# A change to a kernel

A Trainium2 kernel in Tile. Each change is traced through the code before it is run; then its result is given, and at the end why.

## The inputs

From the reference program:

~~~python
D_MODEL = 1024
BATCH = 1
SEQ = 256
DEPTH = 2
CHUNK = 128
N_SGU_GROUPS = 8
SGU_WIDTH = D_MODEL
SGU_GROUP = SGU_WIDTH // N_SGU_GROUPS
DIFF_HEAD_DIM = 64
N_DIFF_HEADS = D_MODEL // (2 * DIFF_HEAD_DIM)
DIFF_QK_WIDTH = N_DIFF_HEADS * 2 * DIFF_HEAD_DIM
DIFF_V_WIDTH = N_DIFF_HEADS * 2 * DIFF_HEAD_DIM
Q_BLOCK = 128
ROPE_THETA = 10000.0
N_BRANCH = 2
IN_WIDTH = 2 * SGU_WIDTH + 2 * DIFF_QK_WIDTH + DIFF_V_WIDTH + N_BRANCH * D_MODEL
SPLITS = [SGU_WIDTH, 2 * SGU_WIDTH, 2 * SGU_WIDTH + DIFF_QK_WIDTH,
          2 * SGU_WIDTH + 2 * DIFF_QK_WIDTH,
          2 * SGU_WIDTH + 2 * DIFF_QK_WIDTH + DIFF_V_WIDTH]
D_FF = 2816
ALPHA = (2.0 * DEPTH) ** 0.25
BETA = (8.0 * DEPTH) ** -0.25
LN_EPS = 1e-5
kernel_name = "hybrid_sgu_diffattn_macaron_deepnorm"
_drawn_inputs = setup_inputs
def setup_inputs(seed: int = 0) -> dict:
    key = jax.random.key(seed)
    ks = jax.random.split(key, 20)
    f32 = jnp.float32
    nrm = lambda k, shape, s: jax.random.normal(k, shape, f32) * s
    x = jax.random.normal(ks[0], (BATCH, SEQ, D_MODEL), f32)
    w_in = nrm(ks[1], (DEPTH, D_MODEL, IN_WIDTH), D_MODEL ** -0.5)
    gate_b = nrm(ks[2], (DEPTH, N_BRANCH, D_MODEL), 0.02)
    sgu_ln_g = 1.0 + nrm(ks[3], (DEPTH, SGU_WIDTH), 0.02)
    sgu_ln_b = nrm(ks[4], (DEPTH, SGU_WIDTH), 0.02)
    sgu_w = nrm(ks[5], (DEPTH, N_SGU_GROUPS, CHUNK, CHUNK), CHUNK ** -0.5)
    sgu_b = 1.0 + nrm(ks[6], (DEPTH, N_SGU_GROUPS, CHUNK), 0.02)
    lam = nrm(ks[7], (DEPTH, 4, DIFF_HEAD_DIM), 0.1)
    diff_ln_g = 1.0 + nrm(ks[8], (DEPTH, 2 * DIFF_HEAD_DIM), 0.02)
    w_branch = jnp.concatenate([
        nrm(ks[9], (DEPTH, 1, SGU_WIDTH, D_MODEL), BETA * SGU_WIDTH ** -0.5),
        nrm(ks[10], (DEPTH, 1, DIFF_V_WIDTH, D_MODEL), BETA * DIFF_V_WIDTH ** -0.5)], axis=1)
    w_out = nrm(ks[11], (DEPTH, D_MODEL, D_MODEL), BETA * D_MODEL ** -0.5)
    ffn_w1 = nrm(ks[12], (DEPTH, 2, D_MODEL, D_FF), D_MODEL ** -0.5)
    ffn_w3 = nrm(ks[13], (DEPTH, 2, D_MODEL, D_FF), D_MODEL ** -0.5)
    ffn_w2 = nrm(ks[14], (DEPTH, 2, D_FF, D_MODEL), BETA * D_FF ** -0.5)
    ln_g = 1.0 + nrm(ks[15], (DEPTH, 3, D_MODEL), 0.02)
    ln_b = nrm(ks[16], (DEPTH, 3, D_MODEL), 0.02)
    return {"x": x, "w_in": w_in, "gate_b": gate_b, "sgu_ln_g": sgu_ln_g,
            "sgu_ln_b": sgu_ln_b, "sgu_w": sgu_w, "sgu_b": sgu_b, "lam": lam,
            "diff_ln_g": diff_ln_g, "w_branch": w_branch, "w_out": w_out,
            "ffn_w1": ffn_w1, "ffn_w3": ffn_w3, "ffn_w2": ffn_w2,
            "ln_g": ln_g, "ln_b": ln_b}
def setup_inputs(seed=0):
    import zlib
    import numpy as np
    out = dict(_drawn_inputs(seed))
    spreads = {}
    factors = {'gate_b': 8.0,
     'sgu_ln_g': 161.768,
     'sgu_ln_b': 161.522,
     'sgu_b': 96.049,
     'lam': 3.78,
     'diff_ln_g': 33.259}
    for name, (base, spread) in spreads.items():
        noise = np.random.default_rng([zlib.crc32(name.encode()), seed]).standard_normal(out[name].shape)
        drawn = base * np.exp(spread * noise) if base else spread * noise
        out[name] = __import__('jax').numpy.asarray(drawn.astype(out[name].dtype))
    for name, factor in factors.items():
        out[name] = (out[name] * factor).astype(out[name].dtype)
    return out
~~~

## The kernel

This version passes the check below.

~~~python
import math
from contextlib import ExitStack, contextmanager, nullcontext
import numpy as np
import concourse.bass as bass
import concourse.tile as tile
from concourse import mybir
from concourse._compat import with_exitstack
from concourse.masks import make_causal_mask, make_identity
F32 = mybir.dt.float32
F32R = mybir.dt.float32r
BF16 = mybir.dt.bfloat16
I32 = mybir.dt.int32
U16 = mybir.dt.uint16
AF = mybir.ActivationFunctionType
ALU = mybir.AluOpType
AX = mybir.AxisListType
P = 128
D = 1024
T = 256
NT = T // P
KT = D // P
DEPTH = 2
DFF = 2816
FT = DFF // P
NB = 5
FB = 4 * NB
FA = FB - 4
HEADS = 8
HD = 64
GROUPS = 8
ALPHA = (2.0 * DEPTH) ** 0.25
EPS = 1e-5
CH = 2048
HC = CH // 2
NEG = -1e30
ROPE_THETA = 10000.0
STEP = 1000
WARM = 37
BIG = 3e38
RAW, HL = 4, 8
RSQRT_START = -554050368.0
def lambda_init(layer):
    return 0.8 - 0.6 * math.exp(-0.3 * layer)
@with_exitstack
def trunk(ctx, tc, x, xT, w13a, w13b, w2, wb, wqk, wa, wbr, wo, gateb, sgug, sgub, sguwT, sgubias, lam, diffg,
          lng, lnb, lngT, lnbT, cosT, sinT, out):
    nc = tc.nc
    V, A, G, PE = nc.vector, nc.scalar, nc.gpsimd, nc.tensor
    ctx.enter_context(tc.manual_schedule(engines={mybir.EngineType.PE}))
    const = ctx.enter_context(tc.tile_pool(name="const", bufs=1))
    raw_pool = ctx.enter_context(tc.tile_pool(name="raw", bufs=RAW))
    hi_pool = ctx.enter_context(tc.tile_pool(name="hi", bufs=HL))
    lo_pool = ctx.enter_context(tc.tile_pool(name="lo", bufs=HL))
    xs = ctx.enter_context(tc.tile_pool(name="xs", bufs=2))
    act = ctx.enter_context(tc.tile_pool(name="act", bufs=26))
    res = ctx.enter_context(tc.tile_pool(name="res", bufs=2))
    tmp = ctx.enter_context(tc.tile_pool(name="tmp", bufs=2))
    small = ctx.enter_context(tc.tile_pool(name="small", bufs=3))
    psum = ctx.enter_context(tc.tile_pool(name="psum", bufs=4, space=bass.MemoryType.PSUM))
    serial = [0]
    def name(s):
        serial[0] += 1
        return f"{s}_{serial[0]}"
    def bank():
        return psum.tile([P, 512], F32, tag="main", name=name("bank"))
    def side_bank():
        return psum.tile([P, 512], F32, tag="side", name=name("sbank"))
    def slots(s, n, dtype=F32):
        return [act.tile([P, 512], dtype, tag="slot", name=name(s)) for _ in range((n + 1) // 2)]
    def view(tiles, per=2):
        return lambda k: tiles[k // per][:, (k % per) * T : (k % per + 1) * T]
    def both(k):
        return x_cat[k // 4][:, k % 4]
    def parts(f):
        return (lambda k: f(k)[:, :T]), (lambda k: f(k)[:, T:])
    def t512(s, n=3):
        return tmp.tile([P, 512], F32, tag="main", name=name(s), bufs=n)
    def s512(s, n=4):
        return tmp.tile([P, 512], F32, tag="side", name=name(s), bufs=n)
    def sm(s, n, dtype=F32, bufs=2):
        return small.tile([P, n], dtype, tag=f"{s}{n}", name=name(s), bufs=bufs)
    chunk = [0]
    def step():
        chunk[0] += 1
        tc.cur_priority = chunk[0] * STEP
    tc.cur_priority = 0
    @contextmanager
    def soon():
        was = tc.cur_priority
        tc.cur_priority = max(0, was - 2 * STEP)
        yield
        tc.cur_priority = was
    clock = [0.0]
    tasks = []
    def beat(w):
        clock[0] += w
        for task in list(tasks):
            if task[0] <= clock[0]:
                turn(task)
    def turn(task):
        try:
            task[0] = clock[0] + next(task[1])
        except StopIteration:
            tasks.remove(task)
    def beside(task, delay):
        tasks.append([clock[0] + delay, task])
    def finish_tasks():
        while tasks:
            for task in list(tasks):
                turn(task)
    latest, added, emptied, silu, turned_by, loaded, spread = [None, None], [None], [None], [None], [None], [None], [None]
    def behind(ins):
        return tc.issue_after(ins) if ins is not None else nullcontext()
    def stream(src, width=CH, sub=HC, lent=(), after=(None, None)):
        step()
        raw = raw_pool.tile([P, CH], F32, tag="raw", name=name("raw"))
        loaded[0] = nc.sync.dma_start(raw[:, :width], src).ins
        out = []
        for o in range(0, width, HC):
            if o // HC in lent:
                hi, lo = ([act.tile([P, 512], F32R, tag="slot", name=name(n)) for _ in range(2)] for n in ("lhi", "llo"))
                at = [(hi[j], lo[j]) for j in range(2)]
            else:
                hi = hi_pool.tile([P, HC], F32R, tag="hi", name=name("whi"))
                lo = lo_pool.tile([P, HC], F32R, tag="lo", name=name("wlo"))
                at = [(hi[:, p : p + sub], lo[:, p : p + sub]) for p in range(0, HC, sub)]
            for p, (h, w) in zip(range(0, HC, sub), at):
                r = raw[:, o + p : o + p + sub]
                with behind(latest[0]):
                    A.activation(h, r, AF.Copy)
                with behind(after[o // HC] or latest[1]):
                    V.tensor_tensor(out=w, in0=r, in1=h.bitcast(F32), op=ALU.subtract)
            out.append((hi, lo))
        return out
    def planes(v):
        return v.bitcast(U16).rearrange("p (w c) -> p w c", w=2)
    def numbers(v):
        return v.bitcast(U16).rearrange("p (c w) -> p w c", w=2)
    def parted(src, out):
        for w in range(2):
            G.tensor_copy(out=planes(out)[:, w], in_=numbers(src)[:, w])
    def moved(src, out):
        nc.sync.dma_start(out.bitcast(U16).rearrange("p (k t) -> p k t", t=P), src.bitcast(U16), transpose=True)
    def joined(src, out, eng):
        for w in range(2):
            eng.tensor_copy(out=numbers(out)[:, w], in_=planes(src)[:, w])
    def transposed(src, out, via, first, second, eng):
        parted(src, out)
        yield first
        with behind(loaded[0]):
            moved(out, via)
        yield second
        joined(via, out, eng)
    def split(hi, lo, src):
        a = A.activation(hi, src, AF.Copy)
        return a.ins, V.tensor_tensor(out=lo, in0=src, in1=hi.bitcast(F32), op=ALU.subtract).ins
    def rsqrt(v, eps):
        ve, y = sm("ve", 1), sm("yi", 1, I32)
        V.tensor_scalar(out=ve, in0=v, scalar1=eps, scalar2=None, op0=ALU.add)
        V.tensor_scalar(out=y, in0=ve.bitcast(I32), scalar1=-0.5, scalar2=RSQRT_START, op0=ALU.mult, op1=ALU.add)
        y = y.bitcast(F32)
        for e in (-26 / 27, -8 / 9, -2 / 3):
            a, z = sm("nwa", 1), sm("nwy", 1)
            V.tensor_scalar(out=a, in0=y, scalar1=y, scalar2=ve, op0=ALU.mult, op1=ALU.mult)
            V.tensor_scalar(out=z, in0=a, scalar1=3.0 * 2.0 ** e, scalar2=y, op0=ALU.subtract, op1=ALU.mult)
            y = z
        return y
    def rsqrt4(v, scale):
        ve, y = sm("ve", 4), sm("yi", 4, I32)
        G.tensor_scalar(out=ve, in0=v, scalar1=scale, scalar2=None, op0=ALU.mult)
        G.tensor_scalar(out=y, in0=ve.bitcast(I32), scalar1=-0.5, scalar2=RSQRT_START, op0=ALU.mult, op1=ALU.add)
        y = y.bitcast(F32)
        for e in (-26 / 27, -8 / 9, -2 / 3):
            a, z = sm("nwa", 4), sm("nwy", 4)
            G.tensor_tensor(out=a, in0=y, in1=y, op=ALU.mult)
            G.tensor_tensor(out=a, in0=a, in1=ve, op=ALU.mult)
            G.tensor_scalar(out=a, in0=a, scalar1=3.0 * 2.0 ** e, scalar2=None, op0=ALU.subtract)
            G.tensor_tensor(out=z, in0=a, in1=y, op=ALU.mult)
            y = z
        return y
    def three(ps, xh, xl, w_hi, w_lo, start, stop):
        for n, (w, xx) in enumerate([(w_hi, xh), (w_lo, xh), (w_hi, xl)]):
            PE.matmul(ps, xx, w, start=start and n == 0, stop=stop and n == 2)
    def gemm_a2(srcs, xc, zs, rs=lambda: s512("r"), scale=1.0):
        b, got = [], []
        for src in srcs:
            got += stream(src)
            for hi, _ in got[-2:]:
                b.append(bank())
                for k in range(KT):
                    PE.matmul(b[-1], hi[:, k * P : (k + 1) * P], xc(k), start=k == 0, stop=False)
                beat(0.65)
        for n, (_, lo) in enumerate(got):
            s = slice(n % 2 * T, (n % 2 + 1) * T)
            if n % 2 == 0:
                r, z = rs(), zs(n // 2)
            for k in range(KT):
                PE.matmul(b[n][:, :T], lo[:, k * P : (k + 1) * P], xc(k)[:, :T], start=False, stop=k == KT - 1)
            emptied[0] = A.activation(r[:, s], b[n][:, T:], AF.Copy, scale=scale).ins
            if scale == 1.0:
                a = V.tensor_tensor(out=z[:, s], in0=b[n][:, :T], in1=r[:, s], op=ALU.add)
            else:
                a = V.scalar_tensor_tensor(out=z[:, s], in0=b[n][:, :T], scalar=scale, in1=r[:, s], op0=ALU.mult,
                                           op1=ALU.add)
            added[0] = a.ins
            beat(0.35)
            if n % 2:
                yield n // 2, z
    def rows_b(ps, t, k0, piece, xh, xl, kts, c0=0, n=512):
        hi, lo = piece
        for j in range(2):
            k, o = k0 + j, j * 512 + c0
            wh, wl = (w[j][:, c0 : c0 + n] if isinstance(w, list) else w[:, o : o + n] for w in (hi, lo))
            three(ps[:, :n], xh(k)[:, t * P : (t + 1) * P], xl(k)[:, t * P : (t + 1) * P], wh, wl,
                  k == 0, k == kts - 1)
        beat(n / 1024)
    def gemm_b(src, kts, xh, xl, done, tail=4, last=()):
        blocks = [[(bank(), c, n) for c, n in (last if t else ()) or ((0, 512),)] for t in range(NT)]
        held = []
        for c in range(0, kts, 4):
            nk = min(4, kts - c)
            for i, piece in enumerate(stream(src[:, c * 512 : (c + nk) * 512], nk * 512)):
                k = c + 2 * i
                if k >= kts - tail:
                    held.append((k, piece))
                    continue
                for t in range(NT):
                    for ps, o, n in blocks[t]:
                        rows_b(ps, t, k, piece, xh, xl, kts, o, n)
        for t in range(NT):
            for ps, o, n in blocks[t]:
                for k, piece in held:
                    rows_b(ps, t, k, piece, xh, xl, kts, o, n)
                done(t, ps[:, :n], o, n)
    def gemm_b2(srcs, xh, xl, done, norm=None):
        lent, after = [()] * 4, [(None, None)] * 4
        if norm:
            lent = [(0, 1), (0,), (), ()]
            after[1:3] = (None, norm.ends[0]), (norm.ends[0], norm.ends[0])
        ps = [[bank() for _ in range(2)] for _ in range(NT)]
        got = [[None] * 4 for _ in range(2)]
        for t in range(NT):
            for c in range(2):
                if norm:
                    norm.ready(t, c)
                    after[3] = [norm.xlo.get((0, 1))] * 2
                for m in range(2):
                    n = 2 * c + m
                    if t == 0:
                        got[m][2 * c : 2 * c + 2] = stream(srcs[m][:, c * CH : (c + 1) * CH], sub=512, lent=lent[n],
                                                           after=after[n])
                    for i in range(2 * c, 2 * c + 2):
                        rows_b(ps[t][m], t, 2 * i, got[m][i], xh, xl, KT)
            with behind(latest[0] if t == 0 else None):
                done(t, ps[t])
    def gemm_first(srcs, done):
        step()
        ps = [[bank() for _ in range(2)] for _ in range(NT)]
        raw = [[raw_pool.tile([P, CH], F32, tag="raw", name=name("raw")) for _ in range(2)] for _ in range(2)]
        for k0, nk in ((0, 1), (1, 1), (2, 1), (3, 1), (4, 2), (6, 2)):
            xr = slots("xraw", 2)[0][:, : nk * T]
            nc.sync.dma_start(xr, xT[:, k0 * T : (k0 + nk) * T])
            c, k = k0 // 4, k0 % 4
            if nk == 2 or k % 2 == 0:
                w = [[p.tile([P, HC], F32R, tag=n, name=name("w" + n)) for p, n in ((hi_pool, "hi"), (lo_pool, "lo"))]
                     for _ in range(2)]
            for m in range(2):
                (A if k0 + m == 0 else nc.sync).dma_start(raw[c][m][:, k * 512 : (k + nk) * 512],
                                                          srcs[m][:, k0 * 512 : (k0 + nk) * 512])
            x = x_cat[c][:, k : k + nk]
            split(x[:, :, :T], x[:, :, T:], xr.rearrange("p (k t) -> p k t", k=nk))
            ws = [[[v[:, (k + j) % 2 * 512 : (k + j) % 2 * 512 + 512] for v in w[m]] for m in range(2)]
                  for j in range(nk)]
            for j in range(nk):
                for m in range(2):
                    split(*ws[j][m], raw[c][m][:, (k + j) * 512 : (k + j + 1) * 512])
            end = k0 + nk == KT
            for ts in ((0,), (1,)) if end else ((0, 1),):
                for j in range(nk):
                    for m in range(2):
                        hi, lo = ws[j][m]
                        for y, o in ((hi, 0), (hi, T), (lo, 0)):
                            for t in ts:
                                PE.matmul(ps[t][m], x[:, j, o + t * P : o + (t + 1) * P], y,
                                          start=k0 + j == 0 and o == 0 and y is hi,
                                          stop=k0 + j == KT - 1 and y is lo)
                        beat(0.25 * len(ts))
                if end:
                    done(ts[0], ps[ts[0]])
    warm = const.tile([P, P], BF16, name="warm")
    V.memset(warm, 0.0)
    A.activation(sm("first", 1), warm[:, :1], AF.Silu)
    b = side_bank()
    for _ in range(WARM):
        PE.matmul(b[:, :P], warm, warm, start=True, stop=True)
    x_cat = [xs.tile([P, 4, 512], F32R, tag="x", name=name("x")) for _ in range(2)]
    ident = const.tile([P, P], F32, name="ident")
    make_identity(nc, ident)
    mask = const.tile([P, T], F32, name="mask")
    cos_t = const.tile([P, T], F32, name="cos_t")
    sin_t = const.tile([P, T], F32, name="sin_t")
    dgs = const.tile([P, DEPTH], F32, name="dgs")
    gbh = const.tile([P, DEPTH, 2, KT], F32, name="gbh")
    ln_g, ln_b = (const.tile([P, DEPTH, 3, KT], F32, name=n) for n in ("ln_g", "ln_b"))
    neg_lam = []
    x_tok = [res.tile([P, D], F32, tag="y", name=name("xtok")) for _ in range(NT)]
    def setup(after):
        G.memset(mask[:, :P], 0.0)
        make_causal_mask(nc, mask[:, P:], NEG)
        lam_t = s512("lam").rearrange("p (l f d) -> p l f d", l=DEPTH, f=4)
        for dst, src in ((x_tok[0], x[:P, :]), (x_tok[1], x[P:, :]), (cos_t, cosT), (sin_t, sinT), (dgs, diffg),
                         (gbh, gateb), (ln_g, lngT), (ln_b, lnbT), (lam_t, lam.partition_broadcast(P))):
            first = dst
            while len(first.shape) > 2:
                first = first[:, 0]
            V.tensor_copy(first[:, :1], after)
            G.dma_start(dst, src)
        yield 12
        with behind(added[0]):
            V.tensor_scalar(out=gbh, in0=gbh, scalar1=0.5, scalar2=None, op0=ALU.mult)
        pr = s512("lampr").rearrange("p (l f d) -> p l f d", l=DEPTH, f=4)[:, :, :2]
        for j in range(2):
            with behind(added[0]):
                V.tensor_tensor(out=pr[:, :, j], in0=lam_t[:, :, 2 * j], in1=lam_t[:, :, 2 * j + 1], op=ALU.mult)
        ls = const.tile([P, DEPTH, 2], F32, name="ls")
        V.tensor_reduce(out=ls, in_=pr, op=ALU.add, axis=AX.X)
        A.activation(ls, ls, AF.Exp)
        for l in range(DEPTH):
            nl = const.tile([P, 1], F32, name=f"neg_lam{l}")
            V.tensor_scalar(out=nl, in0=ls[:, l, 1:2], scalar1=ls[:, l, 0:1], scalar2=-lambda_init(l),
                            op0=ALU.subtract, op1=ALU.add)
            neg_lam.append(nl)
            with behind(added[0]):
                V.tensor_scalar(out=dgs[:, l : l + 1], in0=dgs[:, l : l + 1], scalar1=1.0 - lambda_init(l),
                                scalar2=None, op0=ALU.mult)
    def bc_load(src, after):
        t = res.tile([P, D], F32, tag="bc", name=name("bc"), bufs=2)
        V.tensor_copy(t[:, :1], after)
        spread[0] = G.dma_start(t, src.partition_broadcast(P)).ins
        return t
    class Norm:
        def __init__(self, l, i, scale, eps, after, last=False):
            self.scale, self.eps, self.last, self.done = scale, eps, last, set()
            self.ends, self.xlo = [None] * NT, {}
            self.gT, self.bT = (v[:, l, i] for v in (ln_g, ln_b))
            self.y = x_tok
            self.group = 256 if last else 512
            self.st = [sm("st", D // self.group * 6, bufs=2) for _ in range(NT)]
            self.g, self.b = bc_load(lng[l, i], after), bc_load(lnb[l, i], after)
            if last:
                A.activation(self.g, self.g, AF.Copy, scale=-0.5)
                self.minus = s512("minus")
                A.activation(self.minus[:, :P], ident, AF.Copy, scale=-1.0)
                self.eps_t = self.minus[:, 2 * P : 2 * P + 1]
                V.memset(self.eps_t, eps)
                with behind(silu[0]):
                    A.activation(sm("first", 1), mask[:, :1], AF.Sqrt)
            else:
                self.x = [xs.tile([P, 4, 512], F32R, tag="x", name=name("x")) for _ in range(2)]
        def part(self, t, c, ps):
            s = slice(c, c + ps.shape[1])
            with behind(self.xlo.get((0, 0))):
                V.scalar_tensor_tensor(out=self.y[t][:, s], in0=self.y[t][:, s], scalar=self.scale, in1=ps,
                                       op0=ALU.mult, op1=ALU.add)
            for o in range(s.start, s.stop, self.group):
                g = o // self.group * 6
                V.bn_stats(out=self.st[t][:, g : g + 6], in_=self.y[t][:, o : o + self.group])
            if self.last and t == NT - 1 and s.stop < D:
                V.tensor_tensor(out=self.y[t][:, s], in0=self.y[t][:, s], in1=self.g[:, s], op=ALU.mult)
        def finish(self, t, waits):
            y = self.y[t]
            mv = sm("mv", 2)
            V.bn_aggr(out=mv, in_=self.st[t])
            if not self.last:
                r = rsqrt(mv[:, 1:2], self.eps)
                for s in (slice(0, 512), slice(512, D)):
                    self.ends[t] = V.tensor_scalar(out=y[:, s], in0=y[:, s], scalar1=mv[:, 0:1], scalar2=r,
                                                   op0=ALU.subtract, op1=ALU.mult).ins
                beside(self.turned(t, waits), 0)
                return
            cuts = [slice(*c) for c in ((768, D), (512, 768), (0, 512))]
            ve, sd, r, a = (sm(n, 1) for n in ("ve", "nwy", "nwa", "nwy"))
            G.tensor_scalar(out=ve, in0=mv[:, 1:2], scalar1=self.eps, scalar2=None, op0=ALU.add)
            A.activation(sd, mv[:, 1:2], AF.Sqrt, bias=self.eps_t)
            rows = [y[:, s] for s in cuts]
            if t == NT - 1:
                rows[1:] = [side_bank()[:, : s.stop - s.start] for s in cuts[1:]]
                for b, s in zip(rows[1:], cuts[1:]):
                    PE.matmul(b, ident, y[:, s], start=True, stop=False)
                diag = self.minus[:, P : 2 * P]
                A.activation(diag, self.minus[:, :P], AF.Copy, scale=mv[:, 0:1])
                for b, s in zip(rows[1:], cuts[1:]):
                    PE.matmul(b, diag, self.g[:, s], start=False, stop=True)
            for s in cuts[: 1 if t == NT - 1 else 3]:
                V.scalar_tensor_tensor(out=y[:, s], in0=y[:, s], scalar=mv[:, 0:1], in1=self.g[:, s],
                                       op0=ALU.subtract, op1=ALU.mult)
            V.reciprocal(out=r, in_=sd)
            V.tensor_scalar(out=a, in0=r, scalar1=r, scalar2=ve, op0=ALU.mult, op1=ALU.mult)
            V.tensor_scalar(out=r, in0=a, scalar1=3.0, scalar2=r, op0=ALU.subtract, op1=ALU.mult)
            for n, (s, v) in enumerate(zip(cuts, rows)):
                V.scalar_tensor_tensor(out=y[:, s], in0=v, scalar=r, in1=self.b[:, s], op0=ALU.mult, op1=ALU.add)
                (nc.sync, A)[n % 2].dma_start(out[t * P : (t + 1) * P, s], y[:, s])
        def turned(self, t, waits):
            for h in range(2):
                yield waits[h]
                self.turn(t, h)
            yield 8
            with behind(self.xlo[1, 1]):
                for v, op in ((self.g, ALU.mult), (self.b, ALU.add)):
                    V.tensor_tensor(out=self.y[t], in0=self.y[t], in1=v, op=op)
        def ready(self, t, h):
            assert (t, h) in self.done, (t, h)
        def turn(self, t, h):
            self.done.add((t, h))
            b = side_bank()
            for k in range(4):
                PE.transpose(b[:, k * P : (k + 1) * P], self.y[t][:, h * 512 + k * P : h * 512 + (k + 1) * P], ident)
            xf = s512("xf")
            hi, lo = (self.x[h][:, :, o + t * P : o + (t + 1) * P] for o in (0, T))
            with soon():
                for k in range(4):
                    s, f = slice(k * P, (k + 1) * P), slice(h * 4 + k, h * 4 + k + 1)
                    A.activation(xf[:, s], b[:, s], AF.Identity, scale=self.gT[:, f], bias=self.bT[:, f])
                with behind((None, self.ends[1])[h] if t == 0 else None):
                    last = split(hi, lo, xf.rearrange("p (k t) -> p k t", k=4))
            self.xlo[t, h] = last[1]
            if (t, h) == (1, 1):
                latest[:] = last
        def close(self):
            nonlocal x_cat
            if not self.last:
                x_cat = self.x
            return self
    def ffn(l, f, i, norm, last=False):
        xh, xl = parts(both)
        h_hi = [act.tile([P, 512], F32R, tag="slot", name=name("hhi")) for _ in range(FT // 2)]
        h_lo = [act.tile([P, 512], F32R, tag="slot", name=name("hlo")) for _ in range(FT // 2)]
        hh, hl = view(h_hi), view(h_lo)
        def front(n, wait):
            def done(t, ps):
                pool, tag = ((act, "val"), (res, "bc"))[n % 2]
                p = pool.tile([P, D], F32, tag=tag, name=name("planes"), bufs=2).rearrange("p (w c) -> p w c", w=2)
                s = p[:, 1]
                silu[0] = A.activation(s, ps[0], AF.Silu).ins
                added[0] = V.tensor_tensor(out=s, in0=s, in1=ps[1], op=ALU.mult).ins
                beside(turned(n, t, s, p, wait[t]), 0)
                if norm is None and (n, t) == (1, 0):
                    beside(setup(s[:, :1]), 0)
            return done
        def turned(n, t, s, p, wait):
            yield from transposed(s, p[:, 0], p[:, 1], wait, 0.6, G)
            x = p[:, 0].rearrange("p (k t) -> p k t", k=4)
            yield 0.6
            for j in range(2):
                k = (n * 4 if n < NB - 1 else FT - 4) // 2 + j
                hi, lo = (v[k].rearrange("p (k t) -> p k t", k=2)[:, :, t * P : (t + 1) * P] for v in (h_hi, h_lo))
                f = x[:, 2 * j : 2 * j + 2]
                with behind(silu[0]):
                    A.activation(hi, f, AF.Copy)
                with behind(added[0]):
                    V.tensor_tensor(out=lo, in0=f, in1=hi.bitcast(F32), op=ALU.subtract)
        for n in range(NB):
            srcs = [w13b[l, f, m * NB + n] for m in range(2)]
            if n == 0 and norm is None:
                gemm_first(srcs, front(n, (10.3, 10.3)))
            else:
                gemm_b2(srcs, xh, xl, front(n, (13.3, 10.3)), norm=norm if n == 0 else None)
        for j in range(FA, FT - 4, 2):
            for m, z in gemm_a2([w13a[l, f, j - FA + m] for m in range(2)], both, lambda m: t512("silu")):
                s = z[:, :T]
                silu[0] = A.activation(s, s, AF.Silu).ins
                V.tensor_tensor(out=s, in0=s, in1=z[:, T:], op=ALU.mult)
                split(hh(j + m), hl(j + m), s)
        ln = Norm(l, i, 2.0 * ALPHA, 4.0 * EPS, s[:, :1], last)
        gemm_b(w2[l, f, 0], FT, hh, hl, lambda t, p, c, n: ln.part(t, 0, p))
        def done(t, p, c, n):
            ln.part(t, 512 + c, p)
            if c + n == 512:
                ln.finish(t, ((2, 1.5), (2, 1))[t])
        gemm_b(w2[l, f, 1], FT, hh, hl, done, tail=14, last=((0, 256), (256, 256)) if last else ())
        return ln.close()
    def mixer(l, i, norm):
        xh, xl = parts(both)
        V_, VAL_ = 0, 1
        U_, GA_, GB_ = 0, 1, 2
        val = [act.tile([P, 2, 512], F32, tag="val", name=name("val"), bufs=2) for _ in range(NT)]
        def got_val(t, ps):
            for h in range(2):
                A.activation(val[t][:, h], ps[h], AF.Copy)
        gemm_b2([wb[l, VAL_, 0], wb[l, VAL_, 1]], xh, xl, got_val, norm=norm)
        hb = slots("hb", 2 * KT, F32R)
        def rope(src, scale):
            (_, z), = gemm_a2([src], both, lambda m: slots("z", 2)[0], lambda: t512("r"), scale)
            sw, r = t512("swap"), slots("qk", 2)[0]
            for h in range(2):
                nc.sync.dma_start(sw[h::2, :], z[1 - h :: 2, :])
            r3, z3, s3 = (v.rearrange("p (j t) -> p j t", j=2) for v in (r, z, sw))
            c, s = (v.unsqueeze(1).to_broadcast([P, 2, T]) for v in (cos_t, sin_t))
            V.tensor_tensor(out=r3, in0=z3, in1=c, op=ALU.mult)
            turned_by[0] = G.tensor_tensor(out=s3, in0=s3, in1=s, op=ALU.mult).ins
            def rest():
                with behind(added[0]):
                    V.tensor_tensor(out=r, in0=r, in1=sw, op=ALU.add)
                yield 0
            beside(rest(), 1.55)
            return r
        def attend(hp, qT, kT):
            mx, sums = sm("mx", 8), sm("sums", 8)
            c4 = sm("c", 4)
            rc = sm("rc", 4)
            def rows(z, m, j, o, n):
                return z[m * HD : (m + 1) * HD, j * T + o : j * T + o + n]
            def scores(t):
                nk = (t + 1) * P
                banks = [side_bank() for _ in range(2)]
                for j in range(2):
                    for m in range(2):
                        PE.matmul(banks[m][:, j * nk : (j + 1) * nk], rows(qT, m, j, t * P, P), rows(kT, m, j, 0, nk),
                                  start=True, stop=True)
                return banks
            def exps(t, banks):
                nk = (t + 1) * P
                pp = []
                for m in range(2):
                    o = m * 4 + t * 2
                    p = s512("pp", 4)[:, : 2 * nk]
                    for j in range(2):
                        s, a = slice(j * nk, (j + 1) * nk), slice(o + j, o + j + 1)
                        V.tensor_tensor_reduce(out=p[:, s], in0=banks[m][:, s], in1=mask[:, T - nk :], scale=-1.0,
                                               scalar=BIG, op0=ALU.add, op1=ALU.min, accum_out=mx[:, a])
                        A.activation(p[:, s], p[:, s], AF.Exp, bias=mx[:, a], scale=-1.0, accum_out=sums[:, a])
                    pp.append(p)
                return pp
            def less(t, pp, out):
                nk = (t + 1) * P
                for j in range(2):
                    s = slice(j * nk, (j + 1) * nk)
                    V.scalar_tensor_tensor(out=out[:, s], in0=pp[1][:, s], scalar=c4[:, t * 2 + j : t * 2 + j + 1],
                                            in1=pp[0][:, s], op0=ALU.mult, op1=ALU.add)
                return out
            banks = [scores(t) for t in (1, 0)]
            second, first = exps(1, banks[0]), exps(0, banks[1])
            yield 1.2
            with behind(added[0]):
                V.reciprocal(out=rc, in_=sums[:, 4:])
            V.scalar_tensor_tensor(out=c4, in0=rc, scalar=neg_lam[l], in1=sums[:, :4], op0=ALU.mult, op1=ALU.mult)
            d1, d0, aT1 = (slots(n, 2)[0] for n in ("d", "d", "aT"))
            d0, aT0 = d0[:, :T], d0[:, T:]
            less(1, second, d1)
            less(0, first, d0)
            yield 1.7
            with behind(turned_by[0]):
                for d, a in ((d1, aT1), (d0, aT0)):
                    parted(d, a)
            yield 2
            for d, a in ((d1, aT1), (d0, aT0)):
                moved(a, d)
            yield 3.6
            with behind(emptied[0]):
                for d, a in ((d1, aT1), (d0, aT0)):
                    for w in range(2):
                        A.activation(numbers(a)[:, w], planes(d)[:, w], AF.Copy)
            yield 2
            b = side_bank()
            for j in range(2):
                h = hp * 2 + j
                v = [val[c][:, h // 4, (h % 4) * P : (h % 4 + 1) * P] for c in range(2)]
                PE.matmul(b[:, j * P : (j + 1) * P], aT0[:, j * P : (j + 1) * P], v[0], start=True, stop=True)
                for c in range(2):
                    PE.matmul(b[:, T + j * P : T + (j + 1) * P], aT1[:, (j * 2 + c) * P : (j * 2 + c + 1) * P],
                               v[c], start=c == 0, stop=c == 1)
            on = slots("on", 2)[0]
            A.activation(on, b, AF.Copy)
            ss, s2 = sm("ss", 4), sm("s2", 4)
            A.activation(s2, sums[:, :4], AF.Square, scale=(2 * HD * EPS) ** 0.5)
            for q in range(4):
                s = slice(q * P, (q + 1) * P)
                A.activation(b[:, s], b[:, s], AF.Square, accum_out=ss[:, q : q + 1])
            yield 0.8
            with behind(turned_by[0]):
                G.tensor_tensor(out=ss, in0=s2, in1=ss, op=ALU.add)
            r = rsqrt4(ss, 1.0 / (2 * HD))
            yield 2.6
            for q in range(4):
                s = slice(q * P, (q + 1) * P)
                with behind(emptied[0]):
                    A.activation(on[:, s], on[:, s], AF.Copy, scale=r[:, q : q + 1])
            yield 0.4
            onT = slots("onT", 2)[0]
            parted(on, onT)
            yield 1.4
            moved(onT, on)
            yield 1.8
            with behind(added[0]):
                joined(on, onT, V)
            yield 0.3
            dl = dgs[:, l : l + 1]
            for j in range(2):
                hi, lo = (hb[hp * 2 + j][:, o : o + T].rearrange("p (t c) -> p t c", t=NT) for o in (0, T))
                f = onT.rearrange("p (t j c) -> p j t c", t=NT, j=2)[:, j]
                with behind(emptied[0]):
                    A.activation(hi, f, AF.Copy, scale=dl)
                with behind(added[0]):
                    V.scalar_tensor_tensor(out=lo, in0=f, scalar=dl, in1=hi.bitcast(F32), op0=ALU.mult,
                                            op1=ALU.subtract)
        for hp in range(HEADS // 2):
            qT = rope(wqk[l, hp, 0], HD ** -0.5)
            kT = rope(wqk[l, hp, 1], 1.0)
            beside(attend(hp, qT, kT), 4.5 + 2.1 * hp)
        gates = []
        for br, sec in ((0, GA_), (1, GB_)):
            gt = slots("gate", KT)
            gates.append(gt)
            for c in range(KT // 2):
                (_, b), = gemm_a2([wa[l, sec, c]], both, lambda m: t512("gz"), lambda: t512("r"))
                for n in range(2):
                    s = slice(n * T, (n + 1) * T)
                    A.activation(gt[c][:, s], b[:, s], AF.Tanh, scale=0.5,
                                 bias=gbh[:, l, br, c * 2 + n : c * 2 + n + 1])
        g_bc, b_bc = (bc_load(v[l], gates[0][0][:, :1]) for v in (sgug, sgub))
        us = []
        def u_part(gps):
            for gp in gps:
                uu = slots("u", 2)[0]
                us.append(uu)
                (_, uu), = gemm_a2([wa[l, U_, gp]], both, lambda m: uu)
                A.activation(uu, uu, AF.Gelu)
        u_part((0, 1))
        vg = [act.tile([P, 2, 512], F32, tag="val", name=name("vg"), bufs=2) for _ in range(NT)]
        vst = [sm("vst", 12, bufs=2) for _ in range(NT)]
        for h in range(2):
            def got_v(t, ps, c, n):
                A.activation(vg[t][:, h], ps, AF.Gelu)
                V.bn_stats(out=vst[t][:, h * 6 : h * 6 + 6], in_=vg[t][:, h])
            gemm_b(wb[l, V_, h], KT, xh, xl, got_v)
        def settle():
            for t in range(NT):
                mv = sm("mv", 2)
                V.bn_aggr(out=mv, in_=vst[t])
                r = rsqrt(mv[:, 1:2], EPS)
                for h in range(2):
                    s = slice(h * 512, h * 512 + 512)
                    V.scalar_tensor_tensor(out=vg[t][:, h], in0=vg[t][:, h], scalar=mv[:, 0:1], in1=g_bc[:, s],
                                            op0=ALU.subtract, op1=ALU.mult)
                    V.scalar_tensor_tensor(out=vg[t][:, h], in0=vg[t][:, h], scalar=r, in1=b_bc[:, s],
                                            op0=ALU.mult, op1=ALU.add)
                    yield 1
        wsT, bsb = slots("wsT", 4), slots("bsb", 4)
        for h in range(2):
            s = slice(h * 512, h * 512 + 512)
            with behind(spread[0]):
                G.dma_start(wsT[h], sguwT[l][:, s])
            G.affine_select(out=wsT[h], in_=wsT[h], compare_op=ALU.is_ge, fill=0.0, base=0,
                            pattern=[[0, GROUPS // 2], [1, P]], channel_multiplier=-1)
            G.dma_start(bsb[h], sgubias[l][s].partition_broadcast(P))
        ha = slots("ha", 2 * KT, F32R)
        def spatial(gp):
            b = side_bank()
            for j in range(2):
                g = gp * 2 + j
                s = slice((g % 4) * P, (g % 4 + 1) * P)
                for t in range(NT):
                    PE.matmul(b[:, j * T + t * P : j * T + (t + 1) * P], vg[t][:, g // 4, s], wsT[g // 4][:, s],
                               start=True, stop=True)
            s1 = s512("sgu", 4)
            bias = bsb[gp // 2][:, (gp % 2) * T : (gp % 2 + 1) * T].rearrange("p (j t) -> p j t", j=2)
            for t in range(NT):
                V.tensor_tensor(out=s1.rearrange("p (j n t) -> p j n t", j=2, n=2)[:, :, t],
                                 in0=b.rearrange("p (j n t) -> p j n t", j=2, n=2)[:, :, t], in1=bias, op=ALU.add)
            V.tensor_tensor(out=s1, in0=s1, in1=us[gp], op=ALU.mult)
            for j in range(2):
                h = ha[gp * 2 + j]
                split(h[:, :T], h[:, T:], s1[:, j * T : (j + 1) * T])
            yield 0
        beside(settle(), 2.6)
        for gp in range(GROUPS // 2):
            beside(spatial(gp), 7.4 + 1.1 * gp)
        u_part((2, 3))
        def branch(br, h):
            for c in range(0, KT // 2, 2):
                for m, b in gemm_a2([wbr[l, br, c + m] for m in range(2)], lambda k: h[k], lambda m: t512("bz")):
                    g = gates[br][c + m]
                    V.scalar_tensor_tensor(out=g, in0=g, scalar=1.0, in1=b, op0=ALU.add, op1=ALU.mult)
                    yield c + m, g
        for _ in branch(1, hb):
            pass
        m_hi, m_lo = slots("mhi", KT, F32R), slots("mlo", KT, F32R)
        for c, m in branch(0, ha):
            V.tensor_tensor(out=m, in0=m, in1=gates[1][c], op=ALU.add)
            split(m_hi[c], m_lo[c], m)
        ln = Norm(l, i, 2.0 * ALPHA, 4.0 * EPS, m[:, :1])
        def done(t, ps):
            for h in range(2):
                ln.part(t, h * 512, ps[h])
            ln.finish(t, ((2, 1.5), (2, 1))[t])
        gemm_b2([wo[l, 0], wo[l, 1]], view(m_hi), view(m_lo), done)
        return ln.close()
    norm = None
    for l in range(DEPTH):
        norm = ffn(l, 0, 0, norm)
        norm = mixer(l, 1, norm)
        norm = ffn(l, 1, 2, norm, last=l == DEPTH - 1)
_INS = ["x", "xT", "w13a", "w13b", "w2", "wb", "wqk", "wa", "wbr", "wo", "gateb", "sgug", "sgub", "sguwT", "sgubias",
        "lam", "diffg", "lng", "lnb", "lngT", "lnbT", "cosT", "sinT"]
def _layout(i):
    c = np.ascontiguousarray
    L = DEPTH
    f = {k: np.asarray(v) for k, v in i.items()}
    x = f["x"].reshape(T, D)
    o = {"x": x, "xT": c(x.reshape(T, KT, P).transpose(2, 1, 0)).reshape(P, KT * T)}
    def cols(w):
        k, n = w.shape[-2:]
        w = w.reshape(*w.shape[:-2], k // P, P, n // P, P)
        a = w.ndim
        return w.transpose(*range(a - 4), a - 2, a - 3, a - 4, a - 1)
    def pairs(w):
        w = cols(w)
        lead = w.shape[:-4]
        n = w.shape[-4]
        w = w.reshape(*lead, n // 2, 2, P, KT, P)
        a = w.ndim
        return c(w.transpose(*range(a - 4), a - 3, a - 4, a - 2, a - 1)).reshape(*lead, n // 2, P, CH)
    def halves(w):
        k, n = w.shape[-2:]
        w = w.reshape(*w.shape[:-2], k // P, P, n // 512, 512)
        a = w.ndim
        w = c(w.transpose(*range(a - 4), a - 2, a - 3, a - 4, a - 1))
        return w.reshape(*w.shape[:-2], (k // P) * 512)
    w13 = f["ffn_w1"], f["ffn_w3"]
    a, b = FA * P, (FT - 4) * P
    o["w13a"] = c(np.stack([cols(w[..., a:b]) for w in w13], axis=4)).reshape(L, 2, FT - FB, P, CH)
    o["w13b"] = c(np.concatenate([halves(np.concatenate([w[..., :a], w[..., b:]], axis=-1)) for w in w13], axis=2))
    o["w2"] = halves(f["ffn_w2"])
    u, v, q, k, val, ga, gb = (f["w_in"][:, :, s * D : (s + 1) * D] for s in range(7))
    o["wb"] = np.stack([halves(w) for w in (v, val)], axis=1)
    q, k = (w.reshape(L, D, -1, 2, HD // 2).swapaxes(-1, -2).reshape(w.shape) for w in (q, k))
    o["wqk"] = np.stack([pairs(w) for w in (q, k)], axis=2)
    o["wa"] = np.stack([pairs(w) for w in (u, ga, gb)], axis=1)
    o["wbr"] = pairs(f["w_branch"])
    o["wo"] = halves(f["w_out"])
    o["gateb"] = c(f["gate_b"].reshape(L, 2, KT, P).transpose(3, 0, 1, 2))
    o["sgug"], o["sgub"] = f["sgu_ln_g"], f["sgu_ln_b"]
    o["sguwT"] = c(f["sgu_w"].transpose(0, 3, 1, 2)).reshape(L, P, GROUPS * P)
    o["sgubias"] = f["sgu_b"].reshape(L, GROUPS * P)
    o["lam"] = f["lam"]
    o["diffg"] = c(f["diff_ln_g"].T)
    o["lng"], o["lnb"] = f["ln_g"], f["ln_b"]
    for k in ("lng", "lnb"):
        o[k + "T"] = c(o[k].reshape(L, 3, KT, P).transpose(3, 0, 1, 2))
    inv = np.float32(ROPE_THETA) ** (-np.arange(0, HD, 2, dtype=np.float32) / np.float32(HD))
    ang = np.arange(T, dtype=np.float32)[:, None] * inv.astype(np.float32)[None, :]
    cs = np.cos(ang.astype(np.float64)).astype(np.float32).T
    sn = np.sin(ang.astype(np.float64)).astype(np.float32).T
    for k, a, b in (("cosT", cs, cs), ("sinT", -sn, sn)):
        o[k] = c(np.tile(np.stack([a, b], axis=1).reshape(HD, T), (2, 1)))
    return o
def kernel(**inputs):
    import concourse.bacc as bacc
    from concourse.bass_utils import run_bass_kernel_spmd
    arrays = _layout(inputs)
    nc = bacc.Bacc("TRN2", target_bir_lowering=False, num_devices=1)
    feed, args = {}, []
    for n in _INS:
        a = np.ascontiguousarray(arrays[n])
        feed[f"in_{n}"] = a
        args.append(nc.dram_tensor(f"in_{n}", a.shape, mybir.dt.from_np(a.dtype), kind="ExternalInput").ap())
    out = nc.dram_tensor("out_x", (T, D), F32, kind="ExternalOutput").ap()
    with tile.TileContext(nc) as tc:
        trunk(tc, *args, out)
    r = run_bass_kernel_spmd(nc, [feed], core_ids=[0])
    return r.results[0]["out_x"].reshape(1, T, D)
~~~

## The check

Each version is built for the chip and then run in the instruction-level simulator with its race detector on. The run must end, and the outputs must be finite and agree with the reference within bounds. A version can fail by a data race, a semaphore race, a deadlock, NaN or inf, wrong values, a read of memory that it has not written, or a refusal by the build. The simulator fills memory that was never written with NaN and refuses most reads of bytes that still belong to an earlier tile. Tile gives a tile its slot at its first write; tiles of one tag take their slots in the order in which the code first writes them, while other ready work may be reordered; a deadlock over slots is found when the kernel is built.

## Change 1, to the kernel above

~~~diff
--- before.py
+++ after.py
@@ -33,6 +33,7 @@
 CH = 2048
 HC = CH // 2
 NEG = -1e30
+TAIL = 8
 ROPE_THETA = 10000.0
 STEP = 1000
 WARM = 37
@@ -42,7 +43,7 @@
 def lambda_init(layer):
     return 0.8 - 0.6 * math.exp(-0.3 * layer)
 @with_exitstack
-def trunk(ctx, tc, x, xT, w13a, w13b, w2, wb, wqk, wa, wbr, wo, gateb, sgug, sgub, sguwT, sgubias, lam, diffg,
+def trunk(ctx, tc, x, xT, w13a, w13b, w2, wb, wqk, wu, wg, wgr, wbr, wbrr, wo, gateb, gatebr, sgug, sgub, sguwT, sgubias, lam, diffg,
           lng, lnb, lngT, lnbT, cosT, sinT, out):
     nc = tc.nc
     V, A, G, PE = nc.vector, nc.scalar, nc.gpsimd, nc.tensor
@@ -482,7 +483,6 @@
     def mixer(l, i, norm):
         xh, xl = parts(both)
         V_, VAL_ = 0, 1
-        U_, GA_, GB_ = 0, 1, 2
         val = [act.tile([P, 2, 512], F32, tag="val", name=name("val"), bufs=2) for _ in range(NT)]
         def got_val(t, ps):
             for h in range(2):
@@ -607,23 +607,34 @@
             qT = rope(wqk[l, hp, 0], HD ** -0.5)
             kT = rope(wqk[l, hp, 1], 1.0)
             beside(attend(hp, qT, kT), 4.5 + 2.1 * hp)
-        gates = []
-        for br, sec in ((0, GA_), (1, GB_)):
-            gt = slots("gate", KT)
+            if hp == 1:
+                gbias = bc_load(gatebr[l], qT[:, :1])
+        gates, grow = [], []
+        def gate_rows(br):
+            gr = [slots("gr", 2)[0] for _ in range(NT)]
+            grow.append(gr)
+            def done(t, ps, c, n):
+                added[0] = V.tensor_tensor(out=gr[t], in0=ps, in1=gbias[:, br * 512 : (br + 1) * 512], op=ALU.add).ins
+                emptied[0] = A.activation(gr[t], gr[t], AF.Tanh, scale=0.5).ins
+            gemm_b(wgr[l, br, 0], KT, xh, xl, done, tail=TAIL)
+        def gate_columns(br):
+            gt = slots("gate", KT // 2)
             gates.append(gt)
-            for c in range(KT // 2):
-                (_, b), = gemm_a2([wa[l, sec, c]], both, lambda m: t512("gz"), lambda: t512("r"))
+            for c in range(KT // 4):
+                (_, b), = gemm_a2([wg[l, br, c]], both, lambda m: t512("gz"), lambda: t512("r"))
                 for n in range(2):
-                    s = slice(n * T, (n + 1) * T)
-                    A.activation(gt[c][:, s], b[:, s], AF.Tanh, scale=0.5,
-                                 bias=gbh[:, l, br, c * 2 + n : c * 2 + n + 1])
+                    s, k = slice(n * T, (n + 1) * T), KT // 2 + c * 2 + n
+                    A.activation(gt[c][:, s], b[:, s], AF.Tanh, scale=0.5, bias=gbh[:, l, br, k : k + 1])
+        for br in range(2):
+            gate_rows(br)
+            gate_columns(br)
         g_bc, b_bc = (bc_load(v[l], gates[0][0][:, :1]) for v in (sgug, sgub))
         us = []
         def u_part(gps):
             for gp in gps:
                 uu = slots("u", 2)[0]
                 us.append(uu)
-                (_, uu), = gemm_a2([wa[l, U_, gp]], both, lambda m: uu)
+                (_, uu), = gemm_a2([wu[l, gp]], both, lambda m: uu)
                 A.activation(uu, uu, AF.Gelu)
         u_part((0, 1))
         vg = [act.tile([P, 2, 512], F32, tag="val", name=name("vg"), bufs=2) for _ in range(NT)]
@@ -676,18 +687,45 @@
         for gp in range(GROUPS // 2):
             beside(spatial(gp), 7.4 + 1.1 * gp)
         u_part((2, 3))
-        def branch(br, h):
-            for c in range(0, KT // 2, 2):
-                for m, b in gemm_a2([wbr[l, br, c + m] for m in range(2)], lambda k: h[k], lambda m: t512("bz")):
-                    g = gates[br][c + m]
-                    V.scalar_tensor_tensor(out=g, in0=g, scalar=1.0, in1=b, op0=ALU.add, op1=ALU.mult)
-                    yield c + m, g
-        for _ in branch(1, hb):
+        m_hi, m_lo = [], []
+        def branch_rows(br, h):
+            def done(t, ps, c, n):
+                g = grow[br][t]
+                a = V.scalar_tensor_tensor(out=g, in0=g, scalar=1.0, in1=ps, op0=ALU.add, op1=ALU.mult)
+                if br == 0:
+                    a = V.tensor_tensor(out=g, in0=g, in1=grow[1][t], op=ALU.add)
+                    beside(turned(t, g, grow[1][t]), 0)
+                added[0] = a.ins
+            gemm_b(wbrr[l, br, 0], KT, lambda k: h[k][:, :T], lambda k: h[k][:, T:], done, tail=8)
+        def turned(t, g, p):
+            parted(g, p)
+            yield (3.2, 4.6)[t]
+            with behind(loaded[0]):
+                moved(p, g)
+            yield 0.1
+            joined(g, p, G)
+            yield (0.5, 1.2)[t]
+            for j in range(2):
+                hi, lo = (v[j].rearrange("p (k t) -> p k t", k=2)[:, :, t * P : (t + 1) * P] for v in (m_hi, m_lo))
+                f = p.rearrange("p (k t) -> p k t", k=4)[:, 2 * j : 2 * j + 2]
+                with behind(emptied[0]):
+                    A.activation(hi, f, AF.Copy)
+                with behind(added[0]):
+                    V.tensor_tensor(out=lo, in0=f, in1=hi.bitcast(F32), op=ALU.subtract)
+        def branch_columns(br, h):
+            for c, b in gemm_a2([wbr[l, br, m] for m in range(2)], lambda k: h[k], lambda m: t512("bz")):
+                g = gates[br][c]
+                V.scalar_tensor_tensor(out=g, in0=g, scalar=1.0, in1=b, op0=ALU.add, op1=ALU.mult)
+                yield c, g
+        branch_rows(1, hb)
+        for _ in branch_columns(1, hb):
             pass
-        m_hi, m_lo = slots("mhi", KT, F32R), slots("mlo", KT, F32R)
-        for c, m in branch(0, ha):
+        m_hi += slots("mhi", KT, F32R)
+        m_lo += slots("mlo", KT, F32R)
+        branch_rows(0, ha)
+        for c, m in branch_columns(0, ha):
             V.tensor_tensor(out=m, in0=m, in1=gates[1][c], op=ALU.add)
-            split(m_hi[c], m_lo[c], m)
+            split(m_hi[KT // 4 + c], m_lo[KT // 4 + c], m)
         ln = Norm(l, i, 2.0 * ALPHA, 4.0 * EPS, m[:, :1])
         def done(t, ps):
             for h in range(2):
@@ -700,8 +738,8 @@
         norm = ffn(l, 0, 0, norm)
         norm = mixer(l, 1, norm)
         norm = ffn(l, 1, 2, norm, last=l == DEPTH - 1)
-_INS = ["x", "xT", "w13a", "w13b", "w2", "wb", "wqk", "wa", "wbr", "wo", "gateb", "sgug", "sgub", "sguwT", "sgubias",
-        "lam", "diffg", "lng", "lnb", "lngT", "lnbT", "cosT", "sinT"]
+_INS = ["x", "xT", "w13a", "w13b", "w2", "wb", "wqk", "wu", "wg", "wgr", "wbr", "wbrr", "wo", "gateb", "gatebr", "sgug",
+        "sgub", "sguwT", "sgubias", "lam", "diffg", "lng", "lnb", "lngT", "lnbT", "cosT", "sinT"]
 def _layout(i):
     c = np.ascontiguousarray
     L = DEPTH
@@ -735,8 +773,12 @@
     o["wb"] = np.stack([halves(w) for w in (v, val)], axis=1)
     q, k = (w.reshape(L, D, -1, 2, HD // 2).swapaxes(-1, -2).reshape(w.shape) for w in (q, k))
     o["wqk"] = np.stack([pairs(w) for w in (q, k)], axis=2)
-    o["wa"] = np.stack([pairs(w) for w in (u, ga, gb)], axis=1)
-    o["wbr"] = pairs(f["w_branch"])
+    o["wu"] = pairs(u)
+    o["wg"] = np.stack([pairs(w[..., 512:]) for w in (ga, gb)], axis=1)
+    o["wgr"] = np.stack([halves(w[..., :512]) for w in (ga, gb)], axis=1)
+    o["wbr"] = pairs(f["w_branch"][..., 512:])
+    o["wbrr"] = halves(f["w_branch"][..., :512])
+    o["gatebr"] = c(f["gate_b"].reshape(L, 2, D)[..., :512]).reshape(L, D)
     o["wo"] = halves(f["w_out"])
     o["gateb"] = c(f["gate_b"].reshape(L, 2, KT, P).transpose(3, 0, 1, 2))
     o["sgug"], o["sgub"] = f["sgu_ln_g"], f["sgu_ln_b"]
~~~

### Trace

1. The diff in order.
- `TAIL = 8`: a constant.
- The signature drops `wa` and adds `wu, wg, wgr, wbrr, gatebr`.
- `U_, GA_, GB_` are removed.
- At `hp == 1`, `gbias` is loaded (pool `res`, tag "bc", bufs 2).
- The first 512 gate columns become token rows through `gemm_b` (two "slot" tiles per branch, two "main" banks). The last 512 stay feature-major (two "slot" tiles).
- `u_part` reads `wu`.
- `branch` splits into `branch_rows` and `branch_columns`. A task `turned` transposes the row half into `m_hi[0:2]` and `m_lo[0:2]`.
- `_INS` and `_layout` follow.

2. Host shapes. `halves(w[..., :512])` takes (L,1024,512) to (L,1,128,4096), and the stack on axis 1 gives (L,2,1,128,4096), so `wgr[l, br, 0]` is [128,4096] and `gemm_b` slices it by 2048. `pairs(w[..., 512:])` gives (L,2,128,2048), stacked (L,2,2,128,2048); `wg[l, br, c]` has c in 0..1. `wbr` is (L,2,2,128,2048) and `wbrr` is (L,2,1,128,4096). `gatebr` is 2×512 per layer, flattened to 1024, and `gbias[:, br * 512 : ...]` picks branch br. `_INS` has the same order as the signature, and no use of `wa` remains.

3. Gate values. The rows compute tanh(0.5·(ps + gate_b)) with the raw bias. The columns compute tanh(0.5·z + gbh), where `gbh` was halved in `setup`. These agree. The column index is `KT // 2 + c * 2 + n`, so c=0 gives 4,5 and c=1 gives 6,7, which matches weights from column 512.

4. Does `gbias` find a "bc" slot without a cycle? Its two predecessors are `Norm.g` and `Norm.b`, last read in `Norm.turned` after `yield 8`. Take clock 0 at `finish(1)`. The task for t=1 turns at 0.5, 2.5, 3.5, then at the first beat past 11.5. `gemm_b2` gives 8 beats and hp=0 another 4, with a beat at 11.65, where the reads are emitted. `gbias` comes at 16. Its `after` value `qT[:, :1]` is written by the multiply in `rope` and then by the add in `rest`, traced before it. Next, `g_bc` takes the other slot and `b_bc` needs `gbias` released; the last read of `gbias` is in `gate_rows(1)`, traced before them. No later-traced reader remains.

5. Operand legality. `V.tensor_tensor(out=gr[t], in0=ps, in1=gbias...)` has one PSUM input and one SBUF input. The stt in `branch_rows` has `g` in SBUF and `ps` in PSUM. The Trainium skill's PSUM page allows VectorE one PSUM tensor input. `parted` and `joined` on G touch only SBUF, so GpSimd's lack of PSUM access is not met. The DMA transpose is issued on `nc.sync`, 2-byte, 128 partitions, into SBUF. Every DMA transpose in the kernel goes through `moved` on sync, so the DMA page's two-stream corruption has no second stream.

6. Is `hb` complete when `branch_rows(1, hb)` reads it? Reads follow trace order, so beats decide. Take 0 at the end of the last `kT`. Each `gate_rows` gives 8×0.5 = 4, and each `gate_columns` gives 2×2 = 4: 16 in all, as before. Then u 4, v 8, u 4 make 32. The hp=3 task is due at 10.8 and turns at 11.0, 12.65, 14.65, 16.65 (or 17.3 by rounding), 20.5 (21), 22.5 (23), 23.5 (24), 26.5 (27), 27 (27.5), 28.65 (29.3), 30.65 (31.3), and ends at 31.3 (31.65). With one more rounding slip the end is near 32. `hb[6]` is first read at the fourth held piece, after three more beats, 33.5. The writes come first.

7. Are `vg` and `ha` in order? v ends at 28. `settle` is due at 30.6 and writes at about 30.65, 31.65, 33 and 34 to 34.5. `spatial` is due at 35.4, 36.5, 37.6 and 38.7, and turns at 35.5, 36.65, 37.95 and 38.95. `branch_rows(1)` ends at 36 and `branch_columns(1)` at 40. All of `ha` is emitted before `branch_rows(0, ha)` starts, and each normalised `vg` half precedes its matmul.

8. The sharpest question: is each half of `m_hi[0:2]` written before the `wo` product reads it? Let C be the clock at `done(0)` of `branch_rows(0)`.
- Beats: C+0.5, 1, 1.5, 2 (t=1 rows, then `done(1)`); 2.65, 3.3, 3.95, 4.6, 4.95, 5.3, 5.65, 6.0 (columns); then 0.5 steps in `gemm_b2`.
- t=0: `parted` at 0.5, due 3.7; `moved` at 3.95, due 4.05; `joined` at 4.6, due 5.1; split at 5.3. The first read follows 6.0.
- t=1: `parted` at 2.65, due 7.25; `moved` at 7.5, due 7.6; `joined` at 8.0, due 9.2; split at 9.5.
- `gemm_b2` runs t=0 for eight `rows_b`, 6.0 to 10.0, reading only `[:, 0:128]` of each half. t=1 columns are first read after 10.0.
The margin is one beat, and no comparison is within rounding.

9. Transposed layout. `moved(p, g)` gives out[p,k,t] = src[t, k·128+p] over u16, k = 0..7, planes w = k//4. After `joined(g, p, G)`, `p` holds [feature, k·128 + token], k = 0..3. `[:, 2j:2j+2]` goes to `m_hi[j]` columns k·256 + t·128, which is what `view(m_hi)` reads. Columns fill `m_hi[2 + c]`. The overwrite of `grow[1][t]` by `parted` follows V's add that read it, a tracked dependency.

10. Slots of `act` (26). Gates were 4+4; now gr 2 + gt 2 per branch is again 4, first written one per two beats as before. At the m stage, gr 4, gt 4, ha 8 and m 8 make 24. `m_hi[0..1]` is first written at 5.3, inside `gemm_a2`, before the split into `m_hi[2]`; space covers all eight. The m tiles wait for slots of `hb`, whose readers are PE matmuls of branch 1; these need nothing from `ha` or the m tiles.

11. Banks and streams. With tail 8, four hi/lo pairs of eight are held. Two "main" banks are drained by V ops that depend on `gbias` or `gr` only. For t=1, `behind(loaded[0])` at 7.5 names an already traced `wo` load, whose raw and hi space depends on earlier PE work; t=0 matmuls need no t=1 data. No cycle appears.

12. Weighing: values, layout, slot order and legality all close. The riskiest new access is the t=1 read of `m_hi[0:2]` in the `wo` product, closed by `yield (0.5, 1.2)[t]` landing at C+9.5 against C+10. The forecast is a pass, with the residual risk in scheduler interplay over slots.

Verdict before the run: it passes the check (chance of passing: 88 in 100).

### Result

The version passed the check.

## Why change 1 passed

A near version read memory that it had not written, or went out of bounds:

~~~text
RuntimeError: Attempt to read data for sbuf tensor mhi_720_3815 (id: 630) accessed memory that's potentially conflicting with
  - hb_312_1901 (line 70, id: 292)
~~~

From that version to this one:

~~~diff
--- before.py
+++ after.py
@@ -700,10 +700,10 @@
         def turned(t, g, p):
             parted(g, p)
-            yield (3.6, 5.2)[t]
+            yield (3.2, 4.6)[t]
             with behind(loaded[0]):
                 moved(p, g)
             yield 0.1
             joined(g, p, G)
-            yield (1.4, 1.8)[t]
+            yield (0.5, 1.2)[t]
             for j in range(2):
                 hi, lo = (v[j].rearrange("p (k t) -> p k t", k=2)[:, :, t * P : (t + 1) * P] for v in (m_hi, m_lo))
~~~

The easiest break is the row half of `m_hi` and `m_lo`: a delayed task writes it, and only the clock places those writes ahead of the `wo` product. With C the clock at `done(0)` of `branch_rows(0)`, `gemm_b2` traces its t=0 matmuls from C+6.0 and its t=1 matmuls from C+10.0. The line `yield (0.5, 1.2)[t]`, with `yield (3.2, 4.6)[t]`, puts the splits at C+5.3 and C+9.5.

The near version differs only in these two waits, `(3.6, 5.2)` and `(1.4, 1.8)`. For t=0 it goes 0.5, 4.6, 4.95, then is due at 6.35 and splits at 6.5, after the first `rows_b` has traced its reads of `m_hi[0]`. For t=1 it goes 2.65, 8.0, 8.5, is due at 10.3 and splits at 10.5, again one beat late. The message fits: `mhi_720_3815` is read while its bytes still belong to `hb_312_1901`. The read is likely the t=0 one, since it is traced first; the message does not name the instruction. The deciding rule comes from the code's order and the message: a read traced before its write has nothing to wait for.

The trace in hindsight. The forecast was right, and step 8 decided it: its beats recount to splits at C+5.3 and C+9.5 against reads after C+6.0 and C+10.0. The beat lists of steps 6 and 7 recount as well, to 31.3 for the last write of `hb` and 38.95 for the last of `ha`. The run settles the doubt left open in step 12 about slots: the build found no cycle. It settles nothing about the chip.

To carry over. When a change moves the producer of a matmul operand into a task delayed by a beat clock, add up the beats for each token tile and check that the write is traced before the first matmul that reads that tile's columns.
